# A change to a kernel

A Trainium2 kernel in raw Bass. Each change is traced through the code before it is run; then its result is given, and at the end why.

## The inputs

From the reference program:

~~~python
D_MODEL = 1024
BATCH = 1
SEQ = 512
DEPTH = 2
CTX_LEN = 256
GRID_W = 64
EPS = 1e-6
FOURIER_GROUPS = 4
FOURIER_GD = 64
FOURIER_W = FOURIER_GROUPS * FOURIER_GD
ATT_HEADS = 8
ATT_KV_HEADS = 2
ATT_GROUP = ATT_HEADS // ATT_KV_HEADS
HEAD_DIM = 64
ATT_W = ATT_HEADS * HEAD_DIM
ATT_KV_W = ATT_KV_HEADS * HEAD_DIM
HG_HEADS = 4
HG_DK = 64
HG_DV = 64
HG_W = HG_HEADS * HG_DK
MIX_W = FOURIER_W + ATT_W + HG_W
OFF_FOURIER = 0
OFF_Q = OFF_FOURIER + FOURIER_W
OFF_K = OFF_Q + ATT_W
OFF_V = OFF_K + ATT_KV_W
OFF_FF = OFF_V + ATT_KV_W
OFF_FB = OFF_FF + HG_W
OFF_I = OFF_FB + HG_W
OFF_HQ = OFF_I + HG_W
OFF_G = OFF_HQ + HG_W
PROJ_W = OFF_G + HG_W
D_FF = -(-8 * D_MODEL // (3 * 256)) * 256
ROPE_THETA = 10000.0
Q_BLOCK = 128
HG_CHUNK = 64
N_EVEN = (DEPTH + 1) // 2
N_ODD = DEPTH // 2
D_FF_2 = 2816
NORM_EPS = 1e-6
ATTN_HEADS = 8
ATTN_WIDTH = ATTN_HEADS * HEAD_DIM
ROT_DIM = HEAD_DIM // 4
ROPE_THETA_2 = 500000.0
MOBA_BLOCK = 256
MOBA_TOPK = 3
MOBA_Q_CHUNK = 32
def setup_inputs(seed=0):
    out = dict(first_inputs(seed))
    for name, value in second_inputs(seed + 1).items():
        if name != "x":
            out[name + "_2"] = value
    return out
def setup_inputs(seed=0):
    import zlib
    import numpy as np
    out = dict(_drawn_inputs(seed))
    spreads = {}
    factors = {'q_norm': 8.0,
     'k_norm': 8.0,
     'hg_norm': 4.688,
     'lru_gate_a_b_2': 39.458,
     'lru_gate_x_b_2': 8.0}
    for name, (base, spread) in spreads.items():
        noise = np.random.default_rng([zlib.crc32(name.encode()), seed]).standard_normal(out[name].shape)
        drawn = base * np.exp(spread * noise) if base else spread * noise
        out[name] = __import__('jax').numpy.asarray(drawn.astype(out[name].dtype))
    for name, factor in factors.items():
        out[name] = (out[name] * factor).astype(out[name].dtype)
    return out
~~~

## The kernel

This version passes the check below. Parts that the changes do not touch are left out, as marked.

~~~python
import numpy as np
import concourse.bass as bass
from concourse import mybir
F32 = mybir.dt.float32
F32R = mybir.dt.float32r
U8 = mybir.dt.uint8
ALU = mybir.AluOpType
ACT = mybir.ActivationFunctionType
AX_X = mybir.AxisListType.X
P = 128
D = 1024
NC = D // P
SEQ, CTX = 512, 256
TOK = SEQ + CTX
BANK = 512
DEPTH = 2
HD = 64
# ... lines 18 to 21 left out
MOD = 6 * NC
SH_A, SC_A, G_A, SH_F, SC_F, G_F = (NC * j for j in range(6))
# ... lines 24 to 30 left out
    at, n = {}, 0
# ... lines 32 to 36 left out
        at[name] = n
# ... lines 38 to 41 left out
    at, n = {}, 0
# ... lines 43 to 54 left out
FIRST, N_PANELS = panel_starts()
# ... lines 56 to 62 left out
def entered_stages():
    return {FIRST[name] for l in range(DEPTH) for name in (f"a{l}.up0", f"in{l}", f"b{l}.up0")}
def wide_starts():
    return entered_stages() | {FIRST[f"out{l}"] for l in range(DEPTH)}
def split_steps():
    at, n, wide = {}, 1, wide_starts()
    for i in range(N_PANELS):
        at[i] = []
# ... lines 71 to 77 left out
        if i == FIRST["out0"] - 1:
            at["mo"] = [n]
            n += 1
        assert n > i + 1 or i == N_PANELS - 1, i
# ... lines 82 to 88 stand in the diff
    def __init__(self, sem, by=1):
        self.sem, self.by, self.n, self.at, self.final = sem, by, 0, {}, False
    def up(self, instruction, *keys):
        instruction.then_inc(self.sem, self.by)
        self.n += self.by
        for key in keys:
            self.at[key] = self.n
    def mark(self, *keys):
        for key in keys:
            self.at[key] = self.n
    def __getitem__(self, key):
        if self.final:
            return self.sem, self.at[key]
        return self.sem, self.at.get(key, 1)
    def now(self):
        return self.sem, max(self.n, 1)
# ... lines 105 to 110 left out
def program(nc, xT, cvec, cols, panels, ada_panels, w_four, lru_gates, mats, rope1, rope2, dft_x, dft_c, masks,
            causal, head_mask, head_rows, out):
    def semaphore(name):
        return nc.semaphore(name).__enter__()
    block_summed = Signal(semaphore("block_summed"))
    matmul_done = Signal(semaphore("matmul_done"))
    panel_high = Signal(semaphore("panel_high"))
    panel_low = Signal(semaphore("panel_low"))
    scalar_wrote = Signal(semaphore("scalar_wrote"))
    vector_wrote = Signal(semaphore("vector_wrote"))
    gpsimd_wrote = Signal(semaphore("gpsimd_wrote"))
    panel_landed = [Signal(semaphore(f"panel_landed_{s}"), 16) for s in range(2)]
    start_landed = [Signal(semaphore(f"start_landed_{s}"), 16) for s in range(8)]
    ada_landed = [Signal(semaphore(f"ada_landed_{s}"), 16) for s in range(2)]
# ... lines 125 to 138 stand in the diff
        def __init__(self, at):
            self.at = at
        def take(self, name, shape, dt=F32):
# ... lines 142 to 146 left out
    X = keep.take("X", [P, NC, TOK])
    raw = keep.take("raw", [P, 2, PANEL])
    WH = [keep.take(f"WH{s}", [P, NC, 2 * P], F32R) for s in range(2)]
    WL = [keep.take(f"WL{s}", [P, NC, 2 * P], F32R) for s in range(2)]
    C = keep.take("C", [P, NCOL])
    M = keep.take("M", [P, mats.shape[1], P])
    mod = keep.take("mod", [P, DEPTH, MOD, 2])
    SQ = [keep.take(f"SQ{s}", [P, TOK]) for s in range(2)]
    SS = keep.take("SS", [P, TOK])
    RS = keep.take("RS", [P, TOK])
# ... lines 157 to 160 left out
    eps = keep.take("eps", [P, 1])
    one = keep.take("one", [P, 1])
    RC = keep.take("RC", [P, TOK // P])
    cv = keep.take("cv", [P, NC, 32])
    HM = keep.take("HM", [P, 4])
    sh = keep.take("sh", [P, NC, 32])
    shb = keep.take("shb", [P, 4])
    PS = nc.psum_tensor("PS", [P, 8, BANK], F32).__enter__()
    ONES, EYE, BO, RQ, D0, D1, R0, R1, R2, DC, DS = (M[:, j, :] for j in range(11))
    first = -(-keep.at // 256) * 256
    shelf = Shelf(first)
    ring_start = [shelf.take(f"ada_start{s}", [P, NC, 2 * P]) for s in range(6)]
    mix1 = []
# ... lines 174 to 221 left out
    def ffn_buffers(name, at, n, order=("XH", "XL", "HH", "HL")):
# ... lines 223 to 228 left out
    YS = [shelf.take(f"YS{s}", [P, SEQ]) for s in range(2)]
# ... lines 230 to 264 left out
    def emit(te, ac, ve, gp, sp):
        emptied = {}
        def bank(b, signal, *key):
            emptied[b] = (signal, key)
        def wait_bank(b):
            if b in emptied:
                signal, key = emptied[b]
                te.wait_ge(*signal[key])
# ... lines 273 to 281 left out
        def flat(a, n):
            return PS[:, a:a + 2, :].rearrange("p b n -> p (b n)")[:, 0:n]
        def sp_panels():
            for n in range(N_PANELS):
                if n == FIRST["wo0"] + 2:
                    sp_ada_panels()
# ... lines 288 to 293 stand in the diff
                if g >= 2:
                    sp.wait_ge(*T[("at0", "O", g - 2)])
                next_ada_landed[g % 2].up(sp.dma_start(mix1[0]["at_ada"][g % 2].rearrange("p k n -> p (k n)"),
                                                  ada_panels[MOD // 2 + g]), ("at0", g))
        def ac_split(n):
            s = slot_of(n)
            ac.wait_ge(*panel_landed[n % 2][n])
            if earlier_of(n) is not None:
                ac.wait_ge(*B[("panel", earlier_of(n))])
            H.up(ac.activation(WH[s].rearrange("p k n -> p (k n)"), raw[:, n % 2, :], ACT.Copy), n)
        def ve_split(n):
            s = slot_of(n)
            ve.wait_ge(*H[n])
            L.up(ve.tensor_tensor(WL[s].rearrange("p k n -> p (k n)"), raw[:, n % 2, :],
                                  WH[s].bitcast(F32).rearrange("p k n -> p (k n)"), ALU.subtract), n)
        def te_gemm(name, n, nk, XH, XL, ctx, ready, evac, beside=None, start=0):
            p0 = FIRST[name]
            for p in range(start, n):
                s = slot_of(p0 + p)
                te.wait_ge(*L[p0 + p])
                for j in range(2):
# ... lines 315 to 320 left out
                    for k in range(nk):
                        if m == 0:
                            ready(k)
                        for q, (w, x) in enumerate(((WH, XH), (WH, XL), (WL, XH))):
                            st, end = k == 0 and q == 0, k == nk - 1 and q == 2
                            lhsT = w[s][:, k, j * P:(j + 1) * P]
                            t = te.matmul(PS[:, j, :], lhsT, x[:, k, 0:SEQ], start=st, stop=end)
                            if ctx:
                                t = te.matmul(PS[:, 2 + j, 0:CTX], lhsT, x[:, k, SEQ:TOK], start=st, stop=end)
                    B.up(t, (name, m))
                    if j == 1:
                        B.mark(("panel", p0 + p))
# ... lines 333 to 338 stand in the diff
                s, j = slot_of(p0 + m // 2), m % 2
                for q, (w, x) in enumerate(((WH, XH), (WH, XL), (WL, XH))):
# ... lines 341 to 347 left out
            for k in range(NC):
# ... lines 349 to 351 left out
                for m in range(4):
                    if k == 0:
                        te.wait_ge(*L[p0 + m // 2])
# ... lines 355 to 358 left out
            for m in range(4, 2 * n):
                te.wait_ge(*L[p0 + m // 2])
# ... lines 361 to 367 left out
        def ac_gemm(name, n, evac, beside=None):
            for p in range(n):
                if FIRST[name] + p not in ENTERED:
                    for q in SPLITS[FIRST[name] + p]:
                        ac_split(q)
                for j in range(2):
                    if beside:
                        beside(p, j)
                    evac(2 * p + j, j)
                if beside:
                    beside(p, 2)
        def ve_gemm(name, n, evac, beside=None):
            for p in range(n):
                if FIRST[name] + p not in ENTERED:
                    for q in SPLITS[FIRST[name] + p]:
                        ve_split(q)
                for j in range(2):
                    if beside:
                        beside(p, j)
                    evac(2 * p + j, j)
                if beside:
                    beside(p, 2)
        def te_sum(name, c, ctx):
            if c == 0:
                wait_bank(6)
                wait_bank(7)
            te.wait_ge(*A[(name, "square", c)])
            for a, b, q in spans(ctx):
                t = te.matmul(PS[:, 6 + q, 0:b - a], ONES, SQ[c % 2][:, a:b], start=c == 0, stop=c == NC - 1)
            T.up(t, (name, "sum", c))
# ... lines 398 to 443 stand in the diff
                    ahead(c)
                if c >= 2:
                    if not shift and c % 2:
                        ve.wait_ge(*G[(name, "XL", c - 2)])
                for a, b, q in spans(ctx):
# ... lines 449 to 457 stand in the diff
                    for a, b, q in spans(ctx):
# ... lines 459 to 464 stand in the diff
            for c in range(NC):
                ac.wait_ge(*V[(name, "scaled", c)])
                if free:
                    free(c)
                for a, b, q in spans(ctx):
                    t = ac.activation(XH[:, c, a:b], SQ[c % 2][:, a:b], ACT.Identity,
                                      bias=shift(c, q) if shift else 0.0)
                A.up(t, (name, "XH", c))
        def te_normed(name, shift):
            return lambda k: te.wait_ge(*(V if shift or k % 2 == 0 else G)[(name, "XL", k)])
# ... lines 475 to 489 left out
        def te_raw(name, run, XH, XL, ctx, norm_ctx, evac):
            p0 = FIRST[run]
            s = slot_of(p0)
            def bias_parts():
                te.wait_ge(*A[(name, "shift")])
# ... lines 495 to 499 left out
                                      stop=i == 1 and k >= 4, skip_group_check=True)
                T.up(t, (name, "bias parts"))
# ... lines 502 to 512 stand in the diff
                    ready(k)
                    for j in range(2):
                        if k == 0:
                            te.wait_ge(*L[p0 + p])
# ... lines 517 to 519 left out
                        for q, (w, x) in enumerate(((WH, XH), (WH, XL), (WL, XH))):
                            st, end = k == 0 and q == 0, k == NC - 1 and q == 2
# ... lines 522 to 525 left out
                        if k == NC - 1:
                            B.up(t, (run, 2 * p + j))
                            evac(2 * p + j, at + j)
                    if k == NC - 1:
                        B.mark(("panel", p0 + p))
                    else:
# ... lines 532 to 541 stand in the diff
            bias_parts()
            panel(0, 0, lambda k: te.wait_ge(*V[(name, "raw", k)]), raw_done)
            panel(1, 4, te_normed(name, True), lambda k, t: None)
# ... lines 545 to 564 stand in the diff
        def ve_halves(name, XH, XL, src, n, N):
            for c in range(n):
# ... lines 567 to 571 left out
        def gp_ada(name, into, signal, panel, back=None):
            if back:
                gp.wait_ge(*back)
            signal.up(gp.dma_start(into.rearrange("p k n -> p (k n)"), ada_panels[panel]), (name, panel))
        def te_ada_parts(name, panel, ring, landed, m):
            te.wait_ge(*landed[(name, panel)])
            wait_bank(4 + m % 2)
            for k in range(NC):
                g = slice(k % 4 * 32, k % 4 * 32 + 32)
                t = te.matmul(PS[g, 4 + m % 2, 0:2 * P], cv[:, k, :], ring[:, k, :], start=k < 4, stop=k >= 4,
                              skip_group_check=True)
            T.up(t, (name, "parts", panel))
        def te_ada_sum(name, panel, AD, m, by):
            te.wait_ge(*by[(name, "parts", panel)])
            wait_bank(6 + m % 2)
            for j in range(2):
                t = te.matmul(PS[:, 6 + m % 2, 2 * j:2 * j + 2], AD[m % 2][:, j * P:(j + 1) * P], HM[:, 2:4],
                              start=True, stop=True)
            T.up(t, (name, "ada", panel))
            bank(6 + m % 2, V, name, "mod", panel)
        def ac_ada_parts(name, panel, AD, m):
            ac.wait_ge(*T[(name, "parts", panel)])
            if (name, m % 2) in ada_use:
                ac.wait_ge(*T[(name, "ada", ada_use[name, m % 2])])
            ada_use[name, m % 2] = panel
            A.up(ac.activation(AD[m % 2][:], PS[:, 4 + m % 2, 0:2 * P], ACT.Copy), (name, "parts", panel))
        def ve_ada_parts(name, panel, AD, m):
            ve.wait_ge(*T[(name, "parts", panel)])
            if (name, m % 2) in ada_use:
                ve.wait_ge(*T[(name, "ada", ada_use[name, m % 2])])
            ada_use[name, m % 2] = panel
            V.up(ve.tensor_copy(AD[m % 2][:], PS[:, 4 + m % 2, 0:2 * P]), (name, "parts", panel))
        def ve_ada_bias(name, panel, m, n=2):
            ve.wait_ge(*T[(name, "ada", panel)])
            ve_ada_add(name, panel, panel, PS[:, 6 + m % 2, 0:4], n)
        def ve_ada_add(name, panel, key, sums, n):
            l, p = panel // (MOD // 2), panel % (MOD // 2)
            scales = SC_A <= 2 * p < SC_A + NC or SC_F <= 2 * p < SC_F + NC
            bias = col("b_ada", l * MOD + p * 2, 2).unsqueeze(2).broadcast_to([P, 2, n])
            V.up(ve.scalar_tensor_tensor(mod[:, l, p * 2:p * 2 + 2, 0:n],
                                         sums.rearrange("p (a b) -> p a b", a=2)[:, :, 0:n],
# ... lines 613 to 645 stand in the diff
                back = T[(name, "parts", start + m - 2)] if m >= 2 else slots_used[m] if slots_used else None
                gp_ada(name, b["ada"][m % 2], ada_landed[m % 2], start + m, back)
# ... lines 648 to 707 stand in the diff
            if l == 0:
                return [(0, UN // 2, True)]
# ... lines 710 to 715 left out
        def te_project(l):
            b = mix1[l]
            for at, to, ctx in project_spans(l):
                name = run_of(l, at)
                def evac(m, to, name=name, ctx=ctx, raw=l and at == 0):
                    bank(to, *((V, name, "raw", m) if raw and m < 2 else (A, name, "x", m)))
# ... lines 722 to 732 stand in the diff
                ac_enter1("wi1", run_of(1, 0), b["XH"], True, gain_of(l, SH_A))
            else:
                ac_normed("wi0", b["XH"], True, gain_of(l, SH_A))
            for at, to, ctx in project_spans(l):
                name = run_of(l, at)
                def evac(m, j, name=name, at=at):
                    first = l and at == 0
                    if first and m < 2:
                        return
# ... lines 742 to 754 stand in the diff
                    u = b["U"][:, 2 * at + m, :]
                    if l and at == 0 and m < 2:
                        ve.wait_ge(*B[(name, m)])
                        V.up(ve.tensor_tensor(u[:, 0:SEQ], PS[:, j, :], RS[:, 0:SEQ], ALU.mult), (name, "raw", m))
                        ve.wait_ge(*V.now())
                        V.up(ve.tensor_scalar(u[:, 0:SEQ], u[:, 0:SEQ], shb[:, 2 * m:2 * m + 1], None, ALU.add))
# ... lines 761 to 767 stand in the diff
            te.wait_ge(*A[(name, "hsq")])
            for a in range(0, N, BANK):
                wait_bank(to + a // BANK)
                t = te.matmul(PS[:, to + a // BANK, 0:min(N, a + BANK) - a], BO, SQ[sq][:, a:min(N, a + BANK)],
# ... lines 772 to 774 left out
        def ac_head_rsqrt(name, dst, N, to):
            ac.wait_ge(*T[(name, "hms")])
            A.up(ac.activation(dst[:, 0:N], flat(to, N), ACT.Ln, bias=eps[:]))
            ac.wait_ge(*A.now())
# ... lines 779 to 785 left out
        def ve_head_scale(name, dst, src, N, gain):
            ve.wait_ge(*V.now())
# ... lines 788 to 811 left out
        def ve_rotate_cos(name, dst, plain, cos, N):
            V.up(ve.tensor_tensor(SQ[1][:, 0:N], plain, cos[:, 0:N], ALU.mult), (name, "cos"))
            ve.wait_ge(*V.now())
# ... lines 815 to 827 left out
        def te_attend(name, b, tiles, Q, K, Vt, kv_ready, prep, panels=None):
            n = len(tiles)
            def beside(g):
                c, t = divmod(g, n)
                if prep and t < len(prep.parts) and c + 1 < 4:
                    prep.te(c + 1, t, 6 + g % 2)
            def scores(g):
                c, t = divmod(g, n)
                q0, k0, nk, dm = tiles[t]
                if t == 0:
                    te.wait_ge(*G[(name, c, "QR")])
# ... lines 839 to 915 left out
        def ac_attend(name, b, tiles, scale, other=None, panels=None):
            n = len(tiles)
            def beside(g, s):
                c, t = divmod(g, n)
                if other:
                    other(c, 2 * t + s)
            def exps(g, h):
# ... lines 923 to 928 left out
                A.up(ac.activation(b["PB"][h][:, 0:nk], flat(2 * h, nk), ACT.Exp, bias=b["nmax"][h][:],
                                   scale=scale(g // n, q0, h), accum_out=b["rsum"][g % 2][:, h:h + 1]), (name, "exp", g, h))
# ... lines 931 to 960 left out
        def ve_attend(name, b, tiles, dest, mask, scale, prep, other=None, panels=None):
            n = len(tiles)
            def beside(g, s):
                c, t = divmod(g, n)
                if other:
                    other(c, 2 * t + s)
                if prep and s and t < len(prep.parts) and c + 1 < 4:
                    prep.ve(c + 1, t, 6 + g % 2)
# ... lines 969 to 1533 left out
                        V.up(ve.tensor_copy(S[:, 1], new), (name, "S", d))
# ... lines 1535 to 1571 left out
        def ve_square_sum(name, key, u, n, first=False):
            ve.wait_ge(*A[key])
            if not first:
                ve.wait_ge(*V.now())
            V.up(ve.tensor_tensor(SS[:, 0:n], SS[:, 0:n], SQ[u][:, 0:n], ALU.add), (name, "SS"), key + ("added",))
# ... lines 1577 to 1582 left out
        def te_out1(l):
            b, name, ctx = mix1[l], f"wo{l}", l == 0
            fence(te, f"hg{l}")
            def evac(m, j):
                bank(j, V, name, "x", m)
                if ctx:
                    bank(2 + j, V, name, "x", m)
            te_gemm(name, 4, NC, b["XHo"], b["XLo"], ctx, te_halves(name), evac)
        def ac_out1(l):
# ... lines 1592 to 1594 left out
            def evac(m, j):
                ac.wait_ge(*V[(name, "x", m)])
                if m >= 2:
                    ac.wait_ge(*V[(name, "square", m - 2, "added")])
                A.up(ac.activation(SQ[j][:, 0:n], X[:, m, 0:n], ACT.Square), (name, "square", m))
                ac_raw(f"ff{l}", ffn[f"ff{l}"]["XH"], m, l == 0, gain_of(l, SC_F))
            ac_shift(f"ff{l}", l, SH_F, l == 0)
            ac_gemm(name, 4, evac)
        def ve_out1(l):
# ... lines 1604 to 1607 left out
            def evac(m, j):
                ve_add_to_x(name, l, G_A, m, j, l == 0)
                ve_square_sum(f"ff{l}", (name, "square", m), j, n)
                ve_raw(f"ff{l}", ffn[f"ff{l}"]["XH"], ffn[f"ff{l}"]["XL"], m, l == 0, gain_of(l, SC_F))
# ... lines 1612 to 1634 left out
        def ac_ffn1(l):
# ... lines 1636 to 1639 left out
            for g, nk in enumerate(GROUPS):
                up, down = f"{name}.up{g}", f"{name}.down{g}"
                def evac_up(m, j):
                    c = m // 2
                    if j == 0:
                        raw = g == 0 and m == 0
                        ac.wait_ge(*(V[(up, "gated")] if raw else B[(up, m)]))
# ... lines 1647 to 1657 left out
                def evac_down(m, j):
                    if g == len(GROUPS) - 1:
                        ac.wait_ge(*V[(down, "x", m)])
                        if m >= 2:
                            ac.wait_ge(*V[(down, "square", m - 2, "added")])
# ... lines 1663 to 1669 left out
        def ve_ffn1(l):
# ... lines 1671 to 1674 left out
            for g, nk in enumerate(GROUPS):
# ... lines 1676 to 1680 left out
                def evac_up(m, j):
                    c, raw = m // 2, g == 0 and m < 2
                    if raw:
                        ve.wait_ge(*B[(up, m)])
                        ve.wait_ge(*V[(name, "XL", NC - 1)])
                        times_root(SQ[0] if j else b["GA"], j, (up, "up" if j else "gated"))
                    if j == 1:
                        ve.wait_ge(*B[(up, m)])
# ... lines 1689 to 1710 left out
        RN = YS[0]
        def te_enter(before):
            te_stats(before, False, False)
        def entering(name):
            return SPLITS[FIRST[name if name in FIRST else f"{name}.up0"]]
        def ac_enter(name, before, ended_stage, XH, g):
            ac_stats(before, False, False)
            fence(ac, ended_stage)
            for c in range(NC):
                ac.wait_ge(*V[(name, "x", c)])
                A.up(ac.activation(XH[:, c, :], X[:, c, 0:SEQ], ACT.Identity, scale=col("pre", g * NC + c)),
                     (name, "XH", c))
# ... lines 1723 to 1729 stand in the diff
            ve.wait_ge(*V.now())
            ve.wait_ge(*A[(before, "RS")])
# ... lines 1732 to 1767 left out
        def ac_square_sum(name, m, src):
            if m >= 3:
                ac.wait_ge(*V[(name, "square", m - 2, "added")])
# ... lines 1771 to 1809 left out
        def ve_ffn2(name, before, ended_stage, g3, start, x):
# ... lines 1811 to 1813 left out
            ve.wait_ge(*A[(name, "RS")])
            for g, nk in enumerate(GROUPS):
                up, down = f"{name}.up{g}", f"{name}.down{g}"
                def gated(c):
                    ve.wait_ge(*B[(up, 2 * c)])
# ... lines 1819 to 1833 left out
                        V.up(ve.tensor_tensor(SQ[c][:, 0:SEQ], PS[:, place(2 * c + 1), :], RN[:], ALU.mult), (up, "up", c))
# ... lines 1835 to 1878 left out
        def te_in2(l):
            b, name = mix2[l], f"in{l}"
            te_enter(f"a{l}.y")
            def evac(m, to):
                bank(to, V, name, "u", m)
# ... lines 1884 to 1894 left out
            def evac(m, j):
                ve.wait_ge(*B[(name, m)])
                V.up(ve.tensor_tensor(b["U"][:, chunk_of(l, m), :], PS[:, place(m), :], RN[:], ALU.mult), (name, "u", m))
                if l and m >= 2 * NC:
                    ve_short_conv(b, name, m - 2 * NC, b["y"][j])
# ... lines 1900 to 1990 left out
                V.up(ve.tensor_scalar(b["sp"][:], b["sp"][:], 1.0, None, ALU.add), ("lru", "1+e"))
# ... lines 1992 to 1994 left out
                V.up(ve.tensor_tensor(b["sp"][:], b["sp"][:], b["sq"][:], ALU.add))
                ve.wait_ge(*V.now())
                V.up(ve.tensor_scalar(b["sp"][:], b["sp"][:], -8.0, None, ALU.mult), ("lru", "sp"))
# ... lines 1998 to 2002 left out
                V.up(ve.tensor_scalar(r, r, b["sp"][:, c:c + 1], None, ALU.mult))
# ... lines 2004 to 2083 left out
        def te_out2(l):
            b, name = mix2[l], f"out{l}"
            def evac(m, to):
                bank(to, A, name, "square", m)
            te_wide(name, 4, b["XHr"], b["XLr"], te_halves(name), evac)
        def ac_out2(l, before):
# ... lines 2090 to 2093 left out
            def evac(m, j):
                ac.wait_ge(*B[(name, m)])
                A.up(ac.activation(b["U"][:, 8 + m, :], PS[:, place(m), :], ACT.Copy), (name, "u", m))
                ac_square_sum(name, m, PS[:, place(m), :])
# ... lines 2098 to 2108 left out
        def ac_end():
            ac_stats("b1.y", False, False)
            for c in range(NC):
                ac.wait_ge(*V[("end", "x", c)])
                out_landed.up(ac.dma_start(out[:, c, :], X[:, c, 0:SEQ]), "out")
        def ve_end():
            ve_stats("b1.y", False)
            ve.wait_ge(*V.now())
            ve.wait_ge(*A[("b1.y", "RS")])
# ... lines 2118 to 2126 left out
        def sync_program():
            sp_start()
            sp_panels()
            sp.wait_ge(*out_landed["out"])
# ... lines 2131 to 2154 left out
        def tensor_program():
# ... lines 2156 to 2171 left out
            for l in range(DEPTH):
# ... lines 2173 to 2180 left out
                ended(f"out{l}", B, T)
                te_ffn2(f"b{l}", f"out{l}")
                ended(f"b{l}", B, T)
# ... lines 2184 to 2190 stand in the diff
                    fence(ac, "ff0")
                ac_project(l)
                ended(f"wi{l}", A)
# ... lines 2194 to 2213 left out
                ended(f"out{l}", A)
                ac_ffn2(f"b{l}", f"out{l}", f"out{l}", 3 * l + 2)
                ended(f"b{l}", A)
# ... lines 2217 to 2223 stand in the diff
                    fence(ve, "ff0")
                ve_project(l)
                ended(f"wi{l}", V)
# ... lines 2227 to 2315 left out
        for part in range(2):
# ... lines 2317 to 2344 left out
    both = np.concatenate([gate.reshape(D, DFF // P, P), up.reshape(D, DFF // P, P)], 2).reshape(D, 2 * DFF)
    both = column_panels(both)
    out, at = [], 0
# ... lines 2348 to 2351 left out
def lay_out(a):
    a = {k: np.asarray(v) for k, v in a.items()}
    x = np.concatenate([a["x"][0], a["ctx"][0]], 0)
    xT = np.ascontiguousarray(x.T.reshape(NC, P, TOK).transpose(1, 0, 2))
# ... lines 2356 to 2364 left out
    parts = []
# ... lines 2366 to 2378 left out
    ada = np.concatenate([column_panels(a["w_ada"][l]) for l in range(DEPTH)], 0)
# ... lines 2380 to 2385 left out
    return dict(xT=xT, cvec=cvec, cols=np.ascontiguousarray(cols), panels=panels, ada_panels=ada, w_four=w_four,
                lru_gates=gates, **tables())
# ... lines 2388 to 2399 left out
~~~

## The check

Each version is built for the chip and then run in the instruction-level simulator with its race detector on. The run must end, and the outputs must be finite and agree with the reference within bounds. A version can fail by a data race, a semaphore race, a deadlock, NaN or inf, wrong values, a read of memory that it has not written, or a refusal by the build. The simulator fills memory that was never written with NaN and refuses most reads of bytes that still belong to an earlier tile.

## Change 1, to the kernel above

~~~diff
--- before.py
+++ after.py
@@ -82,7 +82,7 @@
         assert i + 1 not in wide or n > i + 2, i
     return at
 SPLITS = split_steps()
-ENTERED = entered_stages() | {FIRST["ff0.up0"], FIRST["wi1"], FIRST["ff1.up0"]}
+ENTERED = entered_stages() | {0} | {FIRST[name] + p for name in ("ff0.up0", "wi1", "ff1.up0") for p in range(2)}
 def place(m):
     return {4: 4, 5: 7}.get(m, m if m < 4 else m % 2)
 class Signal:
@@ -125,14 +125,14 @@
     next_ada_landed = [Signal(semaphore(f"next_ada_landed_{s}"), 16) for s in range(2)]
     const_landed = Signal(semaphore("const_landed"), 16)
     cvec_landed = Signal(semaphore("cvec_landed"), 16)
-    x_landed = Signal(semaphore("x_landed"), 16)
+    x_landed = [Signal(semaphore(f"x_landed_{i}"), 16) for i in range(4)]
     table_landed = Signal(semaphore("table_landed"), 16)
     heads_landed = Signal(semaphore("heads_landed"), 16)
     out_landed = Signal(semaphore("out_landed"), 16)
     B, T, H, L, A, V, G = (block_summed, matmul_done, panel_high, panel_low, scalar_wrote, vector_wrote,
                            gpsimd_wrote)
-    signals = [B, T, H, L, A, V, G, const_landed, cvec_landed, x_landed, table_landed, heads_landed, out_landed]
-    signals += panel_landed + start_landed + ada_landed + next_ada_landed
+    signals = [B, T, H, L, A, V, G, const_landed, cvec_landed, table_landed, heads_landed, out_landed]
+    signals += x_landed + panel_landed + start_landed + ada_landed + next_ada_landed
     arena = nc.sbuf_tensor("arena", [P, 219 * 256], F32).__enter__()
     base = 4352
     class Shelf:
@@ -288,6 +288,8 @@
                 if n >= 2:
                     sp.wait_ge(*L[n - 2])
                 panel_landed[n % 2].up(sp.dma_start(raw[:, n % 2, :], panels[n]), n)
+                if n == 0:
+                    sp_x()
         def sp_ada_panels():
             fence(sp, "fo0")
             for g in range(MOD // 2):
@@ -333,6 +335,25 @@
                     evac(m, j)
                 if beside:
                     beside(p, 2)
+        def te_first(name, XH, XL, ready, beside, evac):
+            p0 = FIRST[name]
+            for k in range(NC):
+                beside(k)
+                ready(k)
+                for j in range(2):
+                    if k == 0:
+                        te.wait_ge(*L[p0])
+                        wait_bank(j)
+                        wait_bank(2 + j)
+                    for q, (w, x) in enumerate(((WH, XH), (WH, XL), (WL, XH))):
+                        st, end = k == 0 and q == 0, k == NC - 1 and q == 2
+                        lhsT = w[0][:, k, j * P:(j + 1) * P]
+                        te.matmul(PS[:, j, :], lhsT, x[:, k, 0:SEQ], start=st, stop=end)
+                        t = te.matmul(PS[:, 2 + j, 0:CTX], lhsT, x[:, k, SEQ:TOK], start=st, stop=end)
+                    if k == NC - 1:
+                        B.up(t, (name, j))
+                        evac(j, j)
+            B.mark(("panel", p0))
         def te_wide(name, n, XH, XL, ready, evac, beside=None, root=None):
             p0 = FIRST[name]
             def step(m, k):
@@ -398,46 +419,46 @@
         def te_stats(name, ctx, summed):
             te_root(name, ctx, summed)
             te_spread_root(name, ctx, summed)
-        def te_root(name, ctx, summed=False):
+        def te_root(name, ctx, summed=False, to=5):
             if summed:
                 te.wait_ge(*A[(name, "SS")])
             else:
                 te.wait_ge(*V[(name, "SS")])
-            wait_bank(5)
+            wait_bank(to)
             for j in range((TOK if ctx else SEQ) // P):
-                t = te.matmul(PS[:, 5, j:j + 1], SS[:, j * P:(j + 1) * P], one[:], start=True, stop=True)
+                t = te.matmul(PS[:, to, j:j + 1], SS[:, j * P:(j + 1) * P], one[:], start=True, stop=True)
             T.up(t, (name, "part"))
-            bank(5, A, name, "root")
-        def te_spread_root(name, ctx, summed=False):
+            bank(to, A, name, "root")
+        def te_spread_root(name, ctx, summed=False, to=6):
             if not summed:
-                wait_bank(6)
+                wait_bank(to)
                 if ctx:
-                    wait_bank(7)
+                    wait_bank(to + 1)
             te.wait_ge(*V[(name, "inv")])
             for j in range((TOK if ctx else SEQ) // P):
-                t = te.matmul(PS[:, 6 + j // 4, (j % 4) * P:(j % 4 + 1) * P], RC[:, j:j + 1].broadcast_to([P, P]), EYE,
+                t = te.matmul(PS[:, to + j // 4, (j % 4) * P:(j % 4 + 1) * P], RC[:, j:j + 1].broadcast_to([P, P]), EYE,
                               start=True, stop=True)
             T.up(t, (name, "bc"))
-            bank(6, A, name, "RS")
+            bank(to, A, name, "RS")
             if ctx:
-                bank(7, A, name, "RS")
-        def ac_stats(name, ctx, summed, into=RS, between=()):
+                bank(to + 1, A, name, "RS")
+        def ac_stats(name, ctx, summed, into=RS, part=5, bc=6, between=()):
             n = TOK if ctx else SEQ
             if summed:
                 ac.wait_ge(*T[(name, "sum", NC - 1)])
                 A.up(ac.activation(SS[:, 0:n], flat(6, n), ACT.Copy), (name, "SS"))
             ac.wait_ge(*T[(name, "part")])
-            A.up(ac.activation(RC[:, 0:n // P], PS[:, 5, 0:n // P], ACT.Sqrt, bias=eps[:],
+            A.up(ac.activation(RC[:, 0:n // P], PS[:, part, 0:n // P], ACT.Sqrt, bias=eps[:],
                                scale=1.0 / P if summed else 1.0 / D), (name, "root"))
             for q in between:
                 ac_split(q)
             ac.wait_ge(*T[(name, "bc")])
-            A.up(ac.activation(into[:, 0:n], flat(6, n), ACT.Copy), (name, "RS"))
+            A.up(ac.activation(into[:, 0:n], flat(bc, n), ACT.Copy), (name, "RS"))
         def ve_stats(name, ctx):
             n = (TOK if ctx else SEQ) // P
             ve.wait_ge(*A[(name, "root")])
             V.up(ve.reciprocal(RC[:, 0:n], RC[:, 0:n]), (name, "inv"))
-        def ve_normed(name, XH, XL, ctx, gain, shift, ahead=None):
+        def ve_normed(name, XH, XL, ctx, gain, shift, ahead=None, after=None):
             ve.wait_ge(*A[(name, "RS")])
             def scale(c):
                 if ahead:
@@ -449,9 +470,10 @@
                     t = ve.scalar_tensor_tensor(SQ[c % 2][:, a:b], X[:, c, a:b], gain(c, q), RS[:, a:b],
                                                 ALU.mult, ALU.mult)
                 V.up(t, (name, "scaled", c))
+            late = (4, 6) if ahead else ()
             scale(0)
             for c in range(NC):
-                if c + 1 < NC:
+                if c + 1 < NC and c + 1 not in late:
                     scale(c + 1)
                 if shift or c % 2 == 0:
                     ve.wait_ge(*A[(name, "XH", c)])
@@ -459,6 +481,10 @@
                         t = ve.scalar_tensor_tensor(XL[:, c, a:b], SQ[c % 2][:, a:b], shift(c, q) if shift else 0.0,
                                                     XH[:, c, a:b].bitcast(F32), ALU.add, ALU.subtract)
                     V.up(t, (name, "XL", c))
+                    if after:
+                        after(c)
+                    if c + 1 in late:
+                        scale(c + 1)
                     if c + 2 < NC:
                         ve.wait_ge(*V.now())
         def ac_normed(name, XH, ctx, shift, free=None):
@@ -502,11 +528,10 @@
                 bank(4, A, name, "bias parts")
             def bias_sum():
                 te.wait_ge(*A[(name, "bias parts")])
-                wait_bank(5)
                 for j in range(2):
-                    t = te.matmul(PS[:, 5, 2 * j:2 * j + 2], RS[:, j * P:(j + 1) * P], HM[:, 2:4], start=True, stop=True)
+                    t = te.matmul(PS[:, 4, 2 * j:2 * j + 2], RS[:, j * P:(j + 1) * P], HM[:, 2:4], start=True, stop=True)
                 T.up(t, (name, "bias"))
-                bank(5, V, name, "bias")
+                bank(4, V, name, "bias")
             def panel(p, at, ready, done):
                 s = slot_of(p0 + p)
                 for k in range(NC):
@@ -532,10 +557,9 @@
                         done(k, t)
             def raw_done(k, t):
                 T.up(t, (name, "raw", k))
-                if k == 0:
-                    bias_sum()
                 if k == 1:
                     te_root(name, norm_ctx)
+                    bias_sum()
                 if k == (2 if ctx else 3):
                     te_spread_root(name, norm_ctx)
             te.wait_ge(*L[p0])
@@ -545,20 +569,22 @@
         def ac_enter1(name, run, XH, norm_ctx, shift):
             ac.wait_ge(*T[(name, "bias parts")])
             A.up(ac.activation(RS[:, 0:2 * P], PS[:, 4, 0:2 * P], ACT.Copy), (name, "bias parts"))
-            for q in SPLITS[FIRST[run]]:
-                ac_split(q)
-            ac_stats(name, norm_ctx, False)
+            ac_stats(name, norm_ctx, False, between=SPLITS[FIRST[run]])
             def free(c):
                 ac.wait_ge(*(T[(name, "raw", c)] if c < NC - 1 else B[(run, 1)]))
             ac_normed(name, XH, norm_ctx, shift, free)
+            for q in SPLITS[FIRST[run] + 1]:
+                ac_split(q)
         def ve_enter1(name, run, XH, XL, norm_ctx, gain, shift):
+            ve_stats(name, norm_ctx)
             ve.wait_ge(*T[(name, "bias")])
-            V.up(ve.tensor_copy(shb[:], PS[:, 5, 0:4]), (name, "bias"))
-            ve_stats(name, norm_ctx)
+            V.up(ve.tensor_copy(shb[:], PS[:, 4, 0:4]), (name, "bias"))
             for q in SPLITS[FIRST[run]]:
                 ve_split(q)
             V.up(ve.memset(SS[:, 0:TOK if norm_ctx else SEQ], 0.0))
             ve_normed(name, XH, XL, norm_ctx, gain, shift)
+            for q in SPLITS[FIRST[run] + 1]:
+                ve_split(q)
         def ac_halves(name, XH, src, n, N):
             for c in range(n):
                 A.up(ac.activation(XH[:, c, 0:N], src(c)[:, 0:N], ACT.Copy), (name, "XH", c))
@@ -613,33 +639,35 @@
                                          1.0 if scales else 0.0, bias, ALU.add, ALU.add),
                  (name, "mod", key), (name, "mods"))
         ada_use = {}
-        plans = {2: ("P0", "S0 P1", "S1 P2", "S2 P3", "S3")}
-        def ada_steps(start, rounds, p, j):
-            x = 2 * (p % 2) + j
-            if (j == 2 and x != 4) or p // 2 >= 4:
+        def ada_steps(p, j):
+            x = 2 * p + j - 2
+            if p == 0 or j == 2:
                 return []
-            return [(what[0], int(what[1]), start + (p // 2) * 2 * rounds + int(what[1]))
-                    for what in plans[rounds][x].split()]
-        def te_ada(name, b, start, rounds):
+            if x == 0:
+                return [("P", 0), ("P", 1)]
+            if x == 1:
+                return [("S", 0), ("S", 1), ("P", 2)]
+            return [("S", x)] + ([("P", x + 1)] if x + 1 < MOD // 2 - NC else [])
+        def te_ada(name, b):
             def beside(p, j):
-                for what, m, panel in ada_steps(start, rounds, p, j):
+                for what, m in ada_steps(p, j):
                     if what == "P":
-                        te_ada_parts(name, panel, b["ada"][m % 2], ada_landed[m % 2], m)
-                        bank(4 + m % 2, A, name, "parts", panel)
+                        te_ada_parts(name, NC + m, b["ada"][m % 2], ada_landed[m % 2], m)
+                        bank(4 + m % 2, A, name, "parts", NC + m)
                     else:
-                        te_ada_sum(name, panel, b["AD"], m, A)
+                        te_ada_sum(name, NC + m, b["AD"], m, A)
             return beside
-        def ac_ada(name, b, start, rounds):
+        def ac_ada(name, b):
             def beside(p, j):
-                for what, m, panel in ada_steps(start, rounds, p, j):
+                for what, m in ada_steps(p, j):
                     if what == "P":
-                        ac_ada_parts(name, panel, b["AD"], m)
+                        ac_ada_parts(name, NC + m, b["AD"], m)
             return beside
-        def ve_ada(name, start, rounds, n=2):
+        def ve_ada(name):
             def beside(p, j):
-                for what, m, panel in ada_steps(start, rounds, p, j):
+                for what, m in ada_steps(p, j):
                     if what == "S":
-                        ve_ada_bias(name, panel, m, n)
+                        ve_ada_bias(name, NC + m, m)
             return beside
         def gp_ada_all(name, b, start, n, slots_used):
             for m in range(n):
@@ -648,60 +676,103 @@
         START = [0, 4, 1, 5, 2, 6, 3, 7]
         def sp_start():
             cvec_landed.up(sp.dma_start(cv[:], cvec))
-            x_landed.up(sp.dma_start(X[:, :, :], xT))
+        def sp_x():
+            for i in range(4):
+                x_landed[i].up(sp.dma_start(X[:, 2 * i:2 * i + 2, :], xT[:, 2 * i:2 * i + 2, :]))
         def gp_start():
             const_landed.up(gp.dma_start(C[:], cols))
             const_landed.up(gp.dma_start(M[:], mats))
             const_landed.up(gp.dma_start(HM[:], head_mask), "all")
+            gp.wait_ge(*x_landed[0].now())
             for s, panel in enumerate(START):
                 gp_ada("st", ring_start[s], start_landed[s], panel)
         def ac_start():
             ac.wait_ge(*cvec_landed.now())
             A.up(ac.activation(cv[:], cv[:], ACT.Silu), "cv")
+            ac_split(0)
             ac.wait_ge(*A["cv"])
             A.up(ac.activation(sh[:], cv[:], ACT.Copy, scale=0.0))
-            ac.wait_ge(*x_landed.now())
             ac.wait_ge(*V["consts"])
             for c in range(NC):
-                if c >= 2:
-                    ac.wait_ge(*T[("wi0", "sum", c - 2)])
-                A.up(ac.activation(SQ[c % 2][:, 0:TOK], X[:, c, :], ACT.Square), ("wi0", "square", c))
-            ac_stats("wi0", True, True)
+                if c % 2 == 0:
+                    ac.wait_ge(*x_landed[c // 2].now())
+                if c >= 3:
+                    ac.wait_ge(*V[("wi0", "square", c - 2, "added")])
+                A.up(ac.activation((SQ[c % 2] if c else SS)[:], X[:, c, :], ACT.Square), ("wi0", "square", c))
+            ac_stats("wi0", True, False, RS, 0, 2, SPLITS[0])
         def ve_start():
             ve.memset(eps[:], EPS)
             V.up(ve.memset(one[:], 1.0), "consts")
+            ve_split(0)
+            for c in range(1, NC):
+                ve_square_sum("wi0", ("wi0", "square", c), c % 2, TOK, c == 1)
+            ve_stats("wi0", True)
+            ve_start_copy(0)
+            ve_start_copy(1)
             ve.wait_ge(*const_landed["all"])
-            for s in range(2):
-                ve_ada_parts("st", START[s], mix1[0]["AD"], s)
-            ve_stats("wi0", True)
-        def ve_start_chunks(c):
+            ve_start_bias(0)
+            ve_start_bias(1)
+            for q in SPLITS[0]:
+                ve_split(q)
+            ve_start_copy(2)
+            ve_start_copy(3)
+            ve_start_bias(2)
+            ve_start_bias(3)
+        def ve_start_copy(s):
+            ve_ada_parts("st", START[s], mix1[0]["AD"], s)
+        def ve_start_bias(s):
+            ve_ada_bias("st", START[s], s)
+        def ve_start_scale(c):
+            if c == 4:
+                ve_start_bias(5)
+            if c == 6:
+                ve_start_bias(7)
             if c % 2 == 0:
-                for s in (c, c + 1):
-                    ve_ada_bias("st", START[s], s)
-                for s in (c + 2, c + 3):
-                    if s < NC:
-                        ve_ada_parts("st", START[s], mix1[0]["AD"], s)
-                ve.wait_ge(*V.now())
+                ve.wait_ge(*V[("st", "mods")])
+        def ve_start_split(c):
+            if c == 1:
+                ve_start_copy(4)
+            if c == 2:
+                ve_start_copy(5)
+                ve_start_bias(4)
+            if c == 3:
+                ve_start_copy(6)
+            if c == 4:
+                ve_start_copy(7)
+                ve_start_bias(6)
+        def te_start_parts(s):
+            te_ada_parts("st", START[s], ring_start[s], start_landed[s], s)
+            bank(4 + s % 2, V, "st", "parts", START[s])
+        def te_start_sum(s):
+            te_ada_sum("st", START[s], mix1[0]["AD"], s, V)
         def te_start():
+            te.wait_ge(*V["consts"])
+            te_root("wi0", True, False, 0)
+            te.wait_ge(*A["cv"])
+            te_start_parts(0)
+            te_start_parts(1)
             te.wait_ge(*const_landed["all"])
-            te.wait_ge(*V["consts"])
-            for c in range(NC):
-                te_sum("wi0", c, True)
-            bank(6, A, "wi0", "SS")
-            bank(7, A, "wi0", "SS")
-            te.wait_ge(*A["cv"])
-            def parts(s):
-                te_ada_parts("st", START[s], ring_start[s], start_landed[s], s)
-                bank(4 + s % 2, V, "st", "parts", START[s])
-            parts(0)
-            parts(1)
-            te_stats("wi0", True, True)
-            for s in range(NC):
-                te_ada_sum("st", START[s], mix1[0]["AD"], s, V)
-                if s % 2:
-                    for x in (s + 1, s + 2):
-                        if x < NC:
-                            parts(x)
+            te_start_sum(0)
+            te_start_sum(1)
+            te_start_parts(2)
+            te_spread_root("wi0", True, False, 2)
+            te_start_parts(3)
+            te_start_sum(2)
+            te_start_sum(3)
+        def te_start_chunk(k):
+            if k == 1:
+                te_start_parts(4)
+            if k == 2:
+                te_start_parts(5)
+                te_start_sum(4)
+            if k == 3:
+                te_start_sum(5)
+                te_start_parts(6)
+            if k == 4:
+                te_start_parts(7)
+                te_start_sum(6)
+            if k == 5:
+                te_start_sum(7)
         def gain_of(l, j):
             return lambda c, q: mod[:, l, j + c, q:q + 1]
         def project_spans(l):
@@ -722,11 +793,12 @@
                     if ctx:
                         bank(2 + to, V, name, "c", m)
                 ready = te_normed(f"wi{l}", True) if at == 0 else (lambda k: None)
-                start = 2 if l and at == 0 else 0
-                if start:
+                if l == 0:
+                    te_first(name, b["XH"], b["XL"], ready, te_start_chunk, evac)
+                elif at == 0:
                     te_raw("wi1", name, b["XH"], b["XL"], False, True, evac)
                 te_gemm(name, to - at, NC, b["XH"], b["XL"], ctx, ready, evac,
-                        te_ada("wi0", b, 8, 2) if l == 0 else None, start)
+                        te_ada("wi0", b) if l == 0 else None, (2 if l else 1) if at == 0 else 0)
         def ac_project(l):
             b = mix1[l]
             if l:
@@ -742,13 +814,14 @@
                     ac.wait_ge(*B[(name, m)])
                     A.up(ac.activation(b["U"][:, 2 * at + m, 0:SEQ], PS[:, 4 + j if first and m < 4 else j, :], ACT.Copy),
                          (name, "x", m))
-                ac_gemm(name, to - at, evac, ac_ada("wi0", b, 8, 2) if l == 0 else None)
+                ac_gemm(name, to - at, evac, ac_ada("wi0", b) if l == 0 else None)
         def ve_project(l):
             b = mix1[l]
             if l:
                 ve_enter1("wi1", run_of(1, 0), b["XH"], b["XL"], True, gain_of(l, SC_A), gain_of(l, SH_A))
             else:
-                ve_normed("wi0", b["XH"], b["XL"], True, gain_of(l, SC_A), gain_of(l, SH_A), ve_start_chunks)
+                ve_normed("wi0", b["XH"], b["XL"], True, gain_of(l, SC_A), gain_of(l, SH_A),
+                          ve_start_scale, ve_start_split)
             for at, to, ctx in project_spans(l):
                 name = run_of(l, at)
                 def evac(m, j, name=name, at=at, ctx=ctx):
@@ -761,7 +834,7 @@
                     if ctx:
                         ve.wait_ge(*B[(name, m)])
                         V.up(ve.tensor_copy(b["U"][:, 2 * at + m, SEQ:TOK], PS[:, 2 + j, 0:CTX]), (name, "c", m))
-                ve_gemm(name, to - at, evac, ve_ada("wi0", 8, 2) if l == 0 else None)
+                ve_gemm(name, to - at, evac, ve_ada("wi0") if l == 0 else None)
         def ac_head_square(name, src, N):
             A.up(ac.activation(SQ[0][:, 0:N], src, ACT.Square), (name, "hsq"))
         def te_head_mean(name, N, sq=0, to=6):
@@ -1723,7 +1796,7 @@
                 if c >= 3:
                     ac.wait_ge(*V[(name, "square", c - 2, "added")])
                 A.up(ac.activation((SQ[c % 2] if c else SS)[:, 0:SEQ], X[:, c, 0:SEQ], ACT.Square), (name, "square", c))
-            ac_stats(name, False, False, RN, entering(name))
+            ac_stats(name, False, False, RN, between=entering(name))
         def ve_enter(name, before, ended_stage, XH, XL, g, start, x):
             ve_stats(before, False)
             fence(ve, ended_stage)
@@ -2184,7 +2257,6 @@
             te_end()
         def scalar_program():
             ac_start()
-            ac_split(0)
             ended("st", A)
             for l in range(DEPTH):
                 if l:
@@ -2217,7 +2289,6 @@
             ac_end()
         def vector_program():
             ve_start()
-            ve_split(0)
             ended("st", V)
             for l in range(DEPTH):
                 if l:
~~~

### Trace

1. Diff in order.
 - `ENTERED` gains panel 0 and the second panels of ff0.up0, wi1 and ff1.up0.
 - `x_landed` becomes four semaphores. X loads move behind panel 0 on sp.
 - `te_first` is new: banks 0-3, `WH[0]`/`WL[0]`.
 - `te_root`, `te_spread_root` and `ac_stats` take bank arguments.
 - `ve_normed` delays scale(4) and scale(6) and calls `after`.
 - `bias_sum` moves from bank 5 to bank 4, after the root.
 - `ac_enter1` moves its splits into `ac_stats`, `ve_enter1` puts `ve_stats` before the bias wait and copy, and both add the splits of the second panel.
 - `ada_steps` is rewritten.
 - The start stage sums squares on Vector in SS and spreads ada parts 4-7 over `te_first`.

2. X loading. `sp_x` writes X chunks 2i and 2i+1 on `x_landed[i]`. Scalar waits `x_landed[c // 2]` at c = 0, 2, 4, 6, so each Square has its bytes. `now()` depends on emission order. The old `x_landed.now()` needed sync emitted first, and `sync_program` stands first in the text, though the calls are left out. With one DMA of 16 per semaphore, the wait is for 16. The new gpsimd wait on `x_landed[0]` only paces loads. sp's panel 0 and `sp_x` have no wait in front, so no cycle starts there. All four join `signals`.

3. Square sums. c=0 goes to SS, c=1 to SQ[1], c=2 to SQ[0]. c=3 rewrites SQ[1] after ("square", 1, "added"). Vector's first add (c=1) waits A of square 1, which also counts square 0, so SS is written. Each later add waits `V.now()`. Does `te_root` see a complete SS? The key (wi0, "SS") is re-marked on each add, and its final mark is c=7. Its matmuls against `one` sum partitions, so the total covers 1024 values and `summed=False` gives scale 1/D. The scale is right.

4. Banks at the start. Root uses bank 0, parts 4/5, sums 6/7, spread 2/3. `flat(2, 768)` covers banks 2 and 3. `te_first` calls `wait_bank(0)` (A root) and `wait_bank(2)`, `wait_bank(3)` (A RS). `EYE` and `HM` are read after `const_landed["all"]`; `one` after `V["consts"]`; `cv` after `A["cv"]`.

5. Deadlock question in the start.
 - Tensor: root, P0, P1, S0, S1, P2, spread, P3, S2, S3.
 - Vector: split 0, adds, inv, C0, C1, B0, B1, SPLITS[0], C2, C3, B2, B3.
 - Scalar: split 0, squares, root, SPLITS[0], RS.
 P2 needs C0; spread needs inv; Vector's split needs Scalar's, which comes after root. C2 needs P2 and S0. S2 needs C2 and B0. Each is met. If SPLITS[0] held panel 2 and it shared panel 0's slot, Scalar would wait for panel 0 before RS. The filling lines are left out; the printed start n=1 and `assert n > i + 1` need panel 1 at step 0, and nothing printed puts panel 2 there.

6. `ve_normed` against `te_start_chunk`.
 - c=0: scale(0), scale(1), XL0. Tensor k=0 runs.
 - c=1: scale(2), XL1, C4. P4 is at k=1 before ready(1), so it needs only XL0.
 - c=2: XL2, C5, B4. P5 and S4 at k=2 need XL1 and C4.
 - c=3: XL3, C6, then scale(4), which runs B5. k=3 has S5 (needs C5) and P6 (bank 4 freed by C4), after XL2.
 - c=4: scale(5), XL4, C7, B6. k=4 has P7 and S6 after XL3.
 - c=5: XL5, scale(6) with B7. S7 at k=5 needs C7 and XL4.
 - c=6, 7: nothing further. No cycle.

7. Are the modulations ready? START maps s=2i to panel i (shift) and s=2i+1 to 4+i (gain). c=0..3 need s=0..3, done before `ve_normed`. c=4 needs s=4, 5: B4 at c=2, B5 inside scale(4). c=6 needs B6 and B7. `ve.wait_ge(*V[("st", "mods")])` is emitted after those ups on Vector's own stream, so it names the latest mark. Scalar reads the shift after "scaled", a later V count.

8. SQ reuse. scale(4) rewrites SQ[0] after XL2, followed by `V.now()` at the end of c=2; XH2 was waited too. scale(5) rewrites SQ[1] after XL3 and the wait ending c=3. scale(6) follows the wait ending c=4, and scale(7) the one ending c=5. scale(0)/scale(1) overwrite the squares read by the last adds; the "mods" wait has a larger V count than both.

9. `te_first` completion. Parts 7 and sum 7 are issued at k=4 and 5, before B at k=7. The Trainium skill states that matmuls start and complete in program order, so an evacuation that waits B of panel 0 still follows the ring reads. A consumer fenced on "st" alone could overwrite rings 4-7 early. The gpsimd program, `slots_used` and the shelf layout are left out, so this stays open.

10. `ada_steps`. PROJ_W = 2304 gives 9 panels, p = 0..8. x = 2p+j-2 runs 0..15. x=0: P0, P1. x=1: S0, S1, P2. x=7: S7, P8. x=15: S15 only, since 16 < 16 fails. All 16 panels 8..23 are covered. S2 at x=2 needs B0 from Vector at x=1, which needs only S0. At x=1 P2 reuses AD[0] after T of S0. The first AD overwrite in wi0 follows T of its P0, behind all st sums on Tensor. `start=1` skips only p=0, which returns nothing.

11. `bias_sum` in bank 4. It waits A "bias parts", the only reader of bank 4. RS holds the parts until `ac_stats` writes it after T "bc", behind the bias matmuls. Vector now does inv first, then waits T bias; Tensor's bias at k=1 needs no inv. Root remains in bank 5, now with no bias occupant, so removing `wait_bank(5)` loses nothing. `bank(4, V, name, "bias")` records the new reader; the wait in `panel(1, 4)` is in left-out lines.

12. Second-panel splits. After `ac_normed`, the split of p0+2 waits B of panel p0, which `free(7)` already awaits through `B[(run, 1)]`. sp's load of it needs L[p0]. Vector emits the matching `ve_split`, and `ENTERED` skips p=1 in both gemms, so nothing is split twice. Panel p0+1 was split earlier, in SPLITS[FIRST[run]].

13. Keyword changes. The printed caller passes `between=entering(name)`; the rest use three positionals. `te_first` operands have the same shapes as the gemm it replaces, with contraction order k outermost and start/stop once per bank. Each of the four banks holds one open group, so no `first_mm` clear harms another.

14. Weighing. No fault follows from the printed lines. The riskiest new access is the deferred read of start rings 4-7; step 9's in-order matmul completion closes it for B-ordered users, while users of the "st" fence are unseen. The forecast is that the version passes, with an overwrite race through that fence the main alternative.

Verdict before the run: it passes the check (chance of passing: 77 in 100).

### Result

The version passed the check. It also gave the right result on a Trainium2 chip.

## Why change 1 passed

A near version failed with a data race:

~~~text
PsumBankConflict: PSUM bank conflict (core 0): Activation READ(PS) and the earlier PE WRITE(PS) both use PSUM bank 5, partitions 0-31, and nothing orders them: the earlier instruction is PE instruction #2954 and engine Activation is only synchronized with PE instructions through #2952.
Prior Instruction I-4959 :  PE Matmult out=[dt.float32@PS_set+2690:[[4096, 128], [1, 2]]] in=[dt.float32@HM_70_set+2:[[4, 128], [1, 2]], dt.float32@RS_61_set+128:[[768, 128], [1, 128]]] start_tensor_calc=True stop_tensor_calc=True tile_size=(128, 128) tile_position=(0, 0)  update:S[matmul_done]++1
[cut]
~~~

From that version to this one:

~~~diff
--- before.py
+++ after.py
@@ -530,7 +530,7 @@
                 te.wait_ge(*A[(name, "bias parts")])
                 for j in range(2):
-                    t = te.matmul(PS[:, 5, P + 2 * j:P + 2 * j + 2], RS[:, j * P:(j + 1) * P], HM[:, 2:4], start=True, stop=True)
+                    t = te.matmul(PS[:, 4, 2 * j:2 * j + 2], RS[:, j * P:(j + 1) * P], HM[:, 2:4], start=True, stop=True)
                 T.up(t, (name, "bias"))
-                bank(5, V, name, "bias")
+                bank(4, V, name, "bias")
             def panel(p, at, ready, done):
                 s = slot_of(p0 + p)
@@ -579,5 +579,5 @@
             ve_stats(name, norm_ctx)
             ve.wait_ge(*T[(name, "bias")])
-            V.up(ve.tensor_copy(shb[:], PS[:, 5, P:P + 4]), (name, "bias"))
+            V.up(ve.tensor_copy(shb[:], PS[:, 4, 0:4]), (name, "bias"))
             for q in SPLITS[FIRST[run]]:
                 ve_split(q)
~~~

The fragile place is `bias_sum` in `te_raw`, now issued right after `te_root(name, norm_ctx)` at `k == 1`. `te_root` writes bank 5, and Scalar reads it through `ac.activation(RC[:, 0:n // P], PS[:, part, 0:n // P], ACT.Sqrt, ...)` with `part=5`. That read waits only for T `"part"`, so the bias matmuls behind the root may run during it.

The near version kept the bias in bank 5, at columns `P + 2 * j`. Its message names that pair: PE #2954, while Activation is synchronized only through #2952. Offset 2690 is 5 × 512 + 130, which is `P + 2 * j` for j = 1, and the operand `RS+128` is the same j. The Activation reader is likely the Sqrt.

Disjoint columns do not help. The Trainium skill's PSUM page counts a conflict by bank and 32-partition quadrant, and the message applies the same rule.

Here the write is `PS[:, 4, 2 * j:2 * j + 2]`. Bank 4's earlier reader is Scalar's copy of the bias parts, and `te.wait_ge(*A[(name, "bias parts")])` stands before the matmuls. Vector's read waits T `"bias"`, and `bank(4, V, name, "bias")` records it for the next user.

The trace in hindsight. The forecast was right. Step 11 decided it: it names bank 4's only earlier reader, the wait on it, and bank 5 left without a bias occupant. Step 14 ranks the ring reads as riskiest; the near run shows bank sharing broke.

Step 13 is false in "the rest use three positionals". `ac_start` passes seven, `"wi0", True, False, RS, 0, 2, SPLITS[0]`, binding `part=0` and `bc=2`, and `ac_enter1` also passes `between=`. All bind correctly.

Step 5 (contents of `SPLITS[0]`), step 9 (users of the "st" fence), step 11 (the wait in `panel(1, 4)`) and step 12 (which panels each split list holds) rest on left-out lines. The pass settles these for the checker, as it does step 2's emission order of `now()`.

To carry over. When a PSUM write is moved behind another matmul whose result a second engine reads, check that no unwaited reader holds the same bank and quadrant; disjoint columns give no protection.
